# Four-branch gated mixing block with cross-attention and squared-ReLU feed-forward

A Trainium2 kernel in Tile, and a series of changes to it. Each change is traced through the code, then its result is given.

The kernel normalises a 512-row input and runs four branches (pooling, dilated attention, a state-space scan and a spatial gating unit). It gates and merges them, then applies cross-attention to a memory and a feed-forward layer. After the first few, weight chunks are fetched in the sequence of `order` by `fetch`, split by `issue` into a high and a low float32r half on ScalarE and VectorE, and most of them consumed by `chunk`, for three-term matmuls in `mm3`. Elementwise work lives in Python generators in `fore` and `back`; each `tick` calls `pump`, unless told not to, and advances every generator by one step, which interleaves that work with the matmuls in code order. Most temporaries share the 52 slots of `gen`, matmul outputs share eight PSUM banks, most raw chunks share three `wraw` slots, and most split chunks share twelve `whl` slots. Semaphores are derived from the tile accesses, so a read is ordered only behind writes that stand ahead of it in the code.

## The inputs

The reference program's inputs, by name, type and shape:

~~~text
x: float32 [1, 512, 1024]
mem: float32 [1, 256, 1024]
rel_bias: float32 [32, 24]
g_mix_pre: float32 [1, 1024]
g_mix_post: float32 [1, 1024]
w_in: float32 [1, 1024, 10752]
gate_b: float32 [1, 4, 1024]
pool_w: float32 [1, 4, 128, 128]
pool_scale: float32 [1, 512]
a_re: float32 [1, 32, 64]
a_im: float32 [1, 32, 64]
log_dt: float32 [1, 32]
b_re: float32 [1, 32, 64, 16]
b_im: float32 [1, 32, 64, 16]
c_re: float32 [1, 32, 16, 64]
c_im: float32 [1, 32, 16, 64]
d_skip: float32 [1, 512]
w_glu: float32 [1, 512, 512]
b_glu: float32 [1, 512]
sgu_ln_g: float32 [1, 512]
sgu_ln_b: float32 [1, 512]
w_s: float32 [1, 4, 128, 128]
b_s: float32 [1, 4, 128]
w_up: float32 [1, 4, 512, 1024]
w_out: float32 [1, 1024, 1024]
g_x_pre: float32 [1, 1024]
g_x_post: float32 [1, 1024]
g_mem: float32 [1, 1024]
w_cq: float32 [1, 1024, 512]
w_ckv: float32 [1, 1024, 1024]
w_co: float32 [1, 512, 1024]
g_ff_pre: float32 [1, 1024]
g_ff_post: float32 [1, 1024]
w_ff1: float32 [1, 1024, 4096]
w_ff2: float32 [1, 4096, 1024]
~~~

## The kernel

This version passes the check below. Parts that the changes do not touch are left out, as marked.

~~~python
from contextlib import ExitStack
import numpy as np
import concourse.bass as bass
import concourse.tile as tile
from concourse import mybir
from concourse._compat import with_exitstack
F32 = mybir.dt.float32
F32R = mybir.dt.float32r
AF = mybir.ActivationFunctionType
ALU = mybir.AluOpType
P = 128
T = 512
D = 1024
EPS = 1e-6
NEG = -1e30
HEADS = 8
NPAIR = 4
NST = 16
NPRE = 5
DILS = (1, 4, 16)
BANDS = (128, 128, 32)
OFF_POOL = 0
OFF_Q = 512
OFF_K = OFF_Q + 1536
OFF_V = OFF_K + 1536
OFF_SSM = 5120
OFF_SGU = OFF_SSM + 512
OFF_GATE = OFF_SGU + 1024
V_GMIX, V_GMEM, V_GATEB, V_POOLS, V_DSK, V_BGLU, V_ARE, V_AIM, V_LDT = 0, 8, 16, 48, 52, 56, 60, 76, 92
NV = 108
R_MIXPOST, R_XPRE, R_XPOST, R_FFPRE, R_FFPOST, R_LN, R_BS = range(7)
C_ID, C_TRI, C_CNT, C_SEL = 0, 128, 256, 320
NC_ = 320 + 512
INV2PI = float(np.float32(1.0 / (2.0 * np.pi)))
MAGIC = float(np.float32(1.5 * 2.0 ** 23))
# ... lines 36 to 38 left out
PI_LIM = float(np.float32(3.1415925))
HALF_PI = float(np.float32(np.pi / 2))
def chunk_order():
# ... lines 42 to 44 left out
    o += [("L", "w_in", OFF_SGU + 128 * c) for c in range(4)]
    def gates(b):
        r = []
        for cp in range(4):
            r += [("L", "w_in", OFF_GATE + b * D + 128 * c) for c in (2 * cp, 2 * cp + 1)]
            r += [("U", "w_up", b, cp)]
        return r
    o += gates(0)
    o += [("L", "w_in", OFF_SSM + 256), ("L", "w_in", OFF_SSM + 384)]
    o += gates(3)
    for g in range(3):
        o += [("R", "w_in", k, OFF_V + 512 * g) for k in range(4)]
    for hp in range(NPAIR):
        for g in range(3):
            o += [("L", "w_in", OFF_Q + 512 * g + 128 * hp), ("L", "w_in", OFF_K + 512 * g + 128 * hp)]
    ahead = gates(2)
    o += ahead[:2] + [("U", "w_glu", 0, cp) for cp in range(2)] + ahead[3:5] + [ahead[2]] + ahead[5:]
    o += gates(1)
    early = [("P", "w_ff1", 128 * c) for c in range(NPRE)]
    for h in range(2):
        for k in range(4):
            o += [("R", "w_out", k, 512 * h)]
            if (h, k) in ((0, 1), (0, 2), (0, 3)):
                o += [early.pop(0)]
    o += [("L", "w_ckv", 128 * c) for c in range(4)]
    for k in range(4):
        o += [("R", "w_ckv", k, 512)]
    for c in range(4):
        o += [("L", "w_cq", 128 * c)]
        if c in (1, 2):
            o += [early.pop(0)]
    o += [("R", "w_co", k, 512 * h) for k in range(2) for h in range(2)]
    o += [("L", "w_ff1", 128 * c) for c in range(NPRE, 32)]
    o += [("R", "w_ff2", k, 512 * h) for h in range(2) for k in range(16)]
    return o
def host_chunk(w, d):
    if d[0] in "LP":
        return w[:, d[2]:d[2] + 128].reshape(8, 128, 128).transpose(1, 0, 2)
    if d[0] == "U":
        return w[d[2]][:, d[3] * 256:d[3] * 256 + 256].reshape(4, 128, 2, 128).transpose(1, 2, 0, 3)
    return w[d[2] * 256:d[2] * 256 + 256, d[3]:d[3] + 512].reshape(2, 128, 512).transpose(1, 0, 2)
@with_exitstack
def body(ctx: ExitStack, tc: tile.TileContext, xT, xn, memT, wch, vec, rows, cst, biasT, poolw, wsT, bst, cbd, out):
# ... lines 88 to 90 left out
    NGEN = 52
    NBIG = 12
    WB = [NBIG // 2]
    RB = 3
    LA = 3
    PER = 8
    NWARM = 12
    con = ctx.enter_context(tc.tile_pool(name="con", bufs=1))
    wraw = ctx.enter_context(tc.tile_pool(name="wraw", bufs=RB))
    whl = ctx.enter_context(tc.tile_pool(name="whl", bufs=NBIG))
    hp_ = ctx.enter_context(tc.tile_pool(name="hp", bufs=1))
    gen = ctx.enter_context(tc.tile_pool(name="gen", bufs=NGEN))
    sm = ctx.enter_context(tc.tile_pool(name="sm", bufs=24))
    ps = ctx.enter_context(tc.tile_pool(name="ps", bufs=8, space=bass.MemoryType.PSUM))
    act, dve, pool, pe, sp = nc.scalar, nc.vector, nc.gpsimd, nc.tensor, nc.sync
    def G(name, dt=F32, shape=None):
        return gen.tile(shape or [P, 512], dt, name=name, tag="g")
    def S(name, n=16, dt=F32):
        return sm.tile([P, n], dt, name=name, tag="s")
    def bank(name):
        return ps.tile([P, 512], F32, name=name, tag="b")
    def f32(a):
        return a.bitcast(F32)
    def acopy(o, i, scale=1.0):
        act.activation(out=o, in_=i, func=AF.Copy, scale=scale)
    def lo_of(lo, hi, src, scale=1.0):
        if isinstance(scale, float) and scale == 1.0:
            dve.tensor_sub(out=lo, in0=src, in1=f32(hi))
        else:
            dve.scalar_tensor_tensor(out=lo, in0=src, scalar=scale, in1=f32(hi), op0=ALU.mult, op1=ALU.subtract)
    fore, back = [], []
    def tick(ahead=True):
        if ahead:
            pump()
        for q in (fore, back):
            for g in list(q):
                if next(g, "end") == "end":
                    q.remove(g)
    def later(g):
        fore.append(g)
    def now(g):
        if next(g, "end") != "end":
            fore.append(g)
    def finish(g):
        while g in fore or g in back:
            tick()
    def drain():
        while fore:
            tick()
    def split(hi, lo, src, scale=1.0):
        acopy(hi, src, scale)
        yield
        lo_of(lo, hi, src, scale)
        yield
    raws, queue, pre, at = [], [], [], [0, 0, 0, 0]
    def fetch(parts=1):
        raw = wraw.tile([P, 1024], F32, name="wr", tag="wr")
        for i in range(parts):
            c = slice(1024 * i // parts, 1024 * (i + 1) // parts)
            sp.dma_start(out=raw[:, c], in_=wch[at[0]][:, c])
        raws.append(raw)
        at[0] += 1
    def issue(parts=1):
        raw = raws.pop(0)
        if order[at[1]][0] == "P":
            pre.append([])
            for i in range(2):
                c = slice(512 * i, 512 * i + 512)
                hi, lo = G("ph", F32R), G("pl", F32R)
                acopy(hi, raw[:, c])
                dve.tensor_sub(out=lo, in0=raw[:, c], in1=f32(hi))
                pre[-1].append((hi, lo))
            at[1] += 1
            return
        hi = whl.tile([P, 1024], F32R, name="wh", tag="w")
        lo = whl.tile([P, 1024], F32R, name="wl", tag="w")
        for i in range(parts):
            c = slice(1024 * i // parts, 1024 * (i + 1) // parts)
            acopy(hi[:, c], raw[:, c])
            dve.tensor_sub(out=lo[:, c], in0=raw[:, c], in1=f32(hi[:, c]))
        queue.append((hi, lo))
        at[1] += 1
    def pump():
        if at[1] < len(order) and (order[at[1]][0] == "P" or len(queue) < min(LA, WB[0] - at[3])):
            while len(raws) < 1:
                fetch()
            issue()
        while at[0] < min(len(order), at[1] + RB - 1):
            fetch()
    def chunk(*d, keep=0):
        while order[at[2]][0] == "P":
            at[2] += 1
        assert order[at[2]] == d, (order[at[2]], d)
        at[2] += 1
        at[3] = keep
        while not queue:
            pump()
        at[3] = keep + 1
        hi, lo = queue.pop(0)
        v, n = {"L": ("p (k c) -> p k c", {"k": 8}), "U": ("p (c k m) -> p c k m", {"c": 2, "k": 4}),
                "R": ("p (k c) -> p k c", {"k": 2})}[d[0]]
        return hi.rearrange(v, **n), lo.rearrange(v, **n)
    def mm3(o, lh, ll, rh, rl, start, stop):
        pe.matmul(out=o, lhsT=lh, rhs=rh, start=start, stop=False)
        pe.matmul(out=o, lhsT=lh, rhs=rl, start=False, stop=False)
        pe.matmul(out=o, lhsT=ll, rhs=rh, start=False, stop=stop)
    def proj(d, ah, al, n=T):
        wh, wl = chunk(*d)
        b = bank("pj")
        for k in range(8):
            mm3(b[:, :n], wh[:, k], wl[:, k], ah(k), al(k), k == 0, k == 7)
            if k == 3 and n == T:
                tick()
        tick()
        return b
    ct = con.tile([P, NC_], F32, name="ct")
    vt = con.tile([P, NV], F32, name="vt")
    ident = ct[:, C_ID:C_ID + 128]
    ones = con.tile([P, P], F32, name="ones")
    mhalf = con.tile([P, 16], F32, name="mhalf")
    mone = con.tile([P, 16], F32, name="mone")
    econ = con.tile([P, 16], F32, name="econ")
    rs0 = con.tile([P, 4], F32, name="rs0")
    selr = con.tile([16, 512], F32R, name="selr")
    gbh = con.tile([P, 32], F32, name="gbh")
    bgh = con.tile([P, 4], F32, name="bgh")
    hh = hp_.tile([P, 8, T], F32R, name="hh", tag="hh")
    hl = hp_.tile([P, 8, T], F32R, name="hl", tag="hl")
    def kth(t):
        return lambda k: t[:, k]
    def gx(k):
        return vt[:, V_GMIX + k:V_GMIX + k + 1]
    xk = [G("xk") for k in range(8)]
    xh = [G("xh", F32R) for k in range(8)]
    xl = [G("xl", F32R) for k in range(8)]
    PIECES = (slice(0, 256), slice(256, 512), slice(512, 1024))
    four = [[t[:, c] for c in PIECES] for t in (wraw.tile([P, 1024], F32, name="wr", tag="wr") for _ in range(3))]
    g0, g1 = G("wr0"), G("wr1")
    four.append([g0[:, 0:256], g0[:, 256:512], g1])
    sp.dma_start(out=vt, in_=vec)
    for n, c in enumerate(PIECES):
        ks = (2 * n, 2 * n + 1) if n < 2 else (4, 5, 6, 7)
        for j in range(4):
            if j % 2 and j // 2 < len(ks):
                sp.dma_start(out=xk[ks[j // 2]], in_=xT[:, ks[j // 2]])
            sp.dma_start(out=four[j][n], in_=wch[j][:, c])
        for k in ks[2:]:
            sp.dma_start(out=xk[k], in_=xT[:, k])
    at[0] = 4
    sp.dma_start(out=ct, in_=cst)
    dve.memset(ones, 1.0)
    dve.memset(mhalf, -0.5)
    dve.memset(mone, -1.0)
    dve.memset(econ, float(np.float32(np.e)))
    acopy(rs0, ones[:, 0:4])
    wu = bank("wu")
    for _ in range(NWARM):
        pe.matmul(out=wu[:, 0:P], lhsT=ones, rhs=ones, start=True, stop=True)
    def xsplit(k):
        acopy(xh[k], xk[k], gx(k))
        lo_of(xl[k], xh[k], xk[k], gx(k))
    four_hl = [[whl.tile([P, 1024], F32R, name=n, tag="w") for n in ("wh", "wl")] for _ in range(4)]
    for n, c in enumerate(PIECES):
        ks = (2 * n, 2 * n + 1) if n < 2 else (4, 5, 6, 7)
        for j in range(4):
            hi, lo = four_hl[j]
            acopy(hi[:, c], four[j][n])
            if j % 2 == 0 and j // 2 < len(ks):
                xsplit(ks[j // 2])
            dve.tensor_sub(out=lo[:, c], in0=four[j][n], in1=f32(hi[:, c]))
        for k in ks[2:]:
            xsplit(k)
    at[1] = at[2] = 4
    def rstd(o, ss, n, scale):
        v = S("var")
        dve.tensor_scalar(out=v[:, :n], in0=ss, scalar1=scale, scalar2=EPS, op0=ALU.mult, op1=ALU.add)
        pool.tensor_tensor(out=o, in0=v[:, :n], in1=mhalf[:, :n], op=ALU.pow)
    def rstd1(o, ms, e):
        v = S("var")
        pool.tensor_scalar(out=v[:, 0:1], in0=ms, scalar1=e, scalar2=None, op0=ALU.add)
        pool.tensor_tensor(out=o, in0=v[:, 0:1], in1=mhalf[:, 0:1], op=ALU.pow)
    def sums(b, acc, nt):
        for i in range(nt):
            pe.matmul(out=b[:, i:i + 1], lhsT=acc[:, i * P:(i + 1) * P], rhs=ones[:, 0:1], start=True, stop=True)
    def spread(b, nt, rs):
        rstd(rs[:, :nt], b[:, :nt], nt, 1.0 / D)
        dg = G("dg")
        for i in range(nt):
            dve.tensor_scalar(out=dg[:, i * P:(i + 1) * P], in0=ident, scalar1=rs[:, i:i + 1], scalar2=None, op0=ALU.mult)
        return dg
    def spread_mm(r, dg, nt):
        for i in range(nt):
            pe.matmul(out=r[:, i * P:(i + 1) * P], lhsT=ones, rhs=dg[:, i * P:(i + 1) * P], start=True, stop=True)
    mag = con.tile([P, NST], F32, name="mag")
    Mc = con.tile([P, NST, 9], F32, name="Mc")
    Ms = con.tile([P, NST, 9], F32, name="Ms")
    Cp = [G(f"Cp{i}", F32, [P, 8, 2, 32]) for i in range(2)]
    EC = G("EC", F32, [P, NST, 32])
    ES = G("ES", F32, [P, NST, 32])
    def ts(o, a, s1, op0, s2=None, op1=None):
        if s2 is None:
            pool.tensor_scalar(out=o, in0=a, scalar1=s1, scalar2=None, op0=op0)
        else:
            pool.tensor_scalar(out=o, in0=a, scalar1=s1, scalar2=s2, op0=op0, op1=op1)
    def tt(o, a, b, op):
        pool.tensor_tensor(out=o, in0=a, in1=b, op=op)
    MUL, ADD, SUB = ALU.mult, ALU.add, ALU.subtract
    seeded = []
    def ssm_params():
        wk = G("wk", F32, [P, 32, 16])
        ids = iter(range(32))
        def N():
            return wk[:, next(ids)]
        are, aim, ldt = (vt[:, c:c + 16] for c in (V_ARE, V_AIM, V_LDT))
        lre, dt, a, th = N(), N(), N(), N()
# ... lines 306 to 400 left out
    def ssm_u(i, b, r=None, wait=0):
        u = G("u")
        if r is None:
            acopy(u, b)
        else:
            dve.tensor_mul(out=u, in0=b, in1=r)
            yield
        for _ in range(wait):
            yield
        uh, ul = G("uh", F32R), G("ul", F32R)
        acopy(uh, u)
        yield
        dve.tensor_sub(out=ul, in0=u, in1=f32(uh))
        u_t[i] = u
        yield
        for q in range(4):
            s = G("U", F32R, [96, 512])
            sl = slice(32 * q, 32 * q + 32)
            for n, v in enumerate((uh, ul, uh)):
                sp.dma_start(out=f32(s[32 * n:32 * n + 32]), in_=f32(v[sl]))
            ust[4 * i + q] = s
        yield
    hs_ = {}
    def ssm_tile(j):
# ... lines 425 to 447 left out
        U = ust.pop(j)
# ... lines 449 to 480 left out
        yield
        while len(seeded) < 2:
            yield
        y = bank("y")
# ... lines 485 to 498 left out
    def ssm():
        live, wait = [], 10
        j = 0
        while j < NST or live:
            if j < NST and wait <= 0 and j in ust and seeded:
                live.append(ssm_tile(j))
                j += 1
                wait = PER
            wait -= 1
            for g in list(live):
                if next(g, "end") == "end":
                    live.remove(g)
            yield
    def branch():
        return [G(f"bh{k}", F32R) for k in range(4)], [G(f"bl{k}", F32R) for k in range(4)]
    pw = G("pw", F32, [P, 4, 128])
    pa = branch()
    def pool_group(g, b, r, wait):
        w = 2 << g
# ... lines 518 to 530 left out
        dve.tensor_mul(out=cur[:, :16], in0=cur[:, :16], in1=ct[:, C_CNT + 16 * g:C_CNT + 16 * g + 16])
        yield
        dve.tensor_sub(out=p[:, :16], in0=cur[:, :16], in1=s0[:, :16])
        for _ in range(6):
            yield
        o = bank("po")
        pe.matmul(out=o, lhsT=pw[:, g], rhs=p, start=True, stop=True)
        yield
        yield from split(pa[0][g], pa[1][g], o, vt[:, V_POOLS + g:V_POOLS + g + 1])
    def first_four(beside):
        bs = [bank(f"f{j}") for j in range(4)]
        for k in range(8):
            for j in range(4):
                hi, lo = (t[:, P * k:P * k + P] for t in four_hl[j])
                mm3(bs[j], hi, lo, xh[k], xl[k], k == 0, k == 7)
            if k in (5, 6):
                next(beside)
        return bs
    def first(i):
        wh, wl = chunk(*order[i])
        b = bank(f"f{i}")
        for k in range(8):
            mm3(b, wh[:, k], wl[:, k], xh[k], xl[k], k == 0, k == 7)
            if k == 3:
                tick()
        tick()
        return b
    def start():
        acc = [G("acc"), G("acc")]
        for k in range(8):
            sq = acc[k] if k < 2 else G("sq")
            act.activation(out=sq, in_=xk[k], func=AF.Square)
            if k > 1:
                dve.tensor_add(out=acc[k % 2], in0=acc[k % 2], in1=sq)
            if k == 3:
                fetch()
                issue()
        dve.tensor_add(out=acc[0], in0=acc[0], in1=acc[1])
        next(params)
        yield
        sb = bank("ssq")
        sums(sb, acc[0], 4)
        dg = spread(sb, 4, rs0)
        back.append(params)
        yield
        yield
        r = bank("rb")
        spread_mm(r, dg, 4)
        R = G("R")
        acopy(R, r)
        yield
        hk = {}
        def h_(k):
            hk[k] = G("hk")
            dve.scalar_tensor_tensor(out=hk[k], in0=xk[k], scalar=gx(k), in1=R, op0=MUL, op1=MUL)
            acopy(hh[:, k], hk[k])
        def l_(k):
            lo_of(hl[:, k], hh[:, k], hk.pop(k))
        now(ssm_u(0, fb[0], R))
        h_(0)
        yield
        now(ssm_u(1, fb[1], R, 14))
        h_(1)
        l_(0)
        back.append(ssm())
        acopy(selr, ct[0:16, C_SEL:C_SEL + 512])
        yield
        for k in range(2, 9):
            if k < 8:
                h_(k)
            l_(k - 1)
            if 2 <= k < 6:
                while fb[k] is None:
                    yield
                pg.append(pool_group(5 - k, fb[k], R, k * 2))
                now(pg[-1])
            yield
    pg = []
    params = ssm_params()
    next(params)
    st_gen = start()
    fb = [None] * 6
    next(st_gen)
    fb[:4] = first_four(st_gen)
    sp.dma_start(out=pw, in_=poolw)
    back.append(st_gen)
    for i in range(4, 6):
        fb[i] = first(i)
    dve.tensor_scalar(out=gbh, in0=vt[:, V_GATEB:V_GATEB + 32], scalar1=0.5, scalar2=None, op0=MUL)
    dve.tensor_scalar(out=bgh, in0=vt[:, V_BGLU:V_BGLU + 4], scalar1=0.5, scalar2=None, op0=MUL)
    def row(r, n=D, off=0):
        t = [G("row") for _ in range(n // 512)]
        for i, x in enumerate(t):
            sp.dma_start(out=x, in_=rows[r, off + 512 * i:off + 512 * i + 512].partition_broadcast(P))
        return t
    ln = row(R_LN)
    bs_row = row(R_BS, 512)[0]
    wsm = G("wsm", F32, [P, 4, 128])
    sp.dma_start(out=wsm, in_=wsT)
    vf = {}
    def seg(a, i):
        return lambda k: a[:, k, P * i:P * i + P]
    def xseg(a, i):
        return lambda k: a[k][:, P * i:P * i + P]
    def stride4(a, r):
        return lambda k: a[:, k].rearrange("p (l r) -> p r l", r=4)[:, r]
    def natural(descs, cols, sink):
        banks, n = [None] * len(cols), len(descs)
        for c, d in enumerate(descs):
            wh, wl = chunk(*d)
            for i, (ah, al) in enumerate(cols):
                if c == 0:
                    banks[i] = bank("nat")
                for kk in range(2):
                    k = 2 * c + kk
                    mm3(banks[i], ah(k), al(k), wh[:, kk], wl[:, kk], k == 0, k == 2 * n - 1)
                if i % 2 == 1:
                    tick()
                if c == n - 1:
                    later(sink(i, banks[i]))
# ... lines 651 to 664 left out
    natural([("R", "w_in", k, OFF_SGU + 512) for k in range(4)], [(xseg(xh, i), xseg(xl, i)) for i in range(4)], sgu_v)
    finish(st_gen)
    tri = ct[:, C_TRI:C_TRI + 128]
    dve.tensor_mul(out=wsm, in0=wsm, in1=tri.unsqueeze(1).to_broadcast([P, 4, 128]))
    da = branch()
    def sgu_u(c, b):
        ug = G("ug")
        act.activation(out=ug, in_=b, func=AF.Gelu_apprx_tanh)
        yield
        while len(vf) < 4:
            yield
        for _ in range(8 + 3 * c):
# ... lines 677 to 690 left out
    merged = {}
    def gate_pair(bi, cp):
        gt = {}
        def gate(c, b):
            gt[c] = G("gt")
            act.activation(out=gt[c], in_=b, func=AF.Tanh, scale=0.5, bias=gbh[:, 8 * bi + c:8 * bi + c + 1])
            yield
        for c in (2 * cp, 2 * cp + 1):
            later(gate(c, proj(("L", "w_in", OFF_GATE + bi * D + 128 * c), kth(hh), kth(hl))))
        return gt
    def gates(bi, br, last=None, ahead=None):
        bh, bl = br
        for cp in range(4):
            gt = ahead[cp] if ahead and cp < 2 else gate_pair(bi, cp)
            def up(c, b, gt):
                if c not in merged:
                    merged[c] = G(f"mg{c}")
                    dve.scalar_tensor_tensor(out=merged[c], in0=gt[c], scalar=1.0, in1=b, op0=ADD, op1=MUL)
                    yield
                    return
                dve.scalar_tensor_tensor(out=gt[c], in0=gt[c], scalar=1.0, in1=b, op0=ADD, op1=MUL)
                yield
                dve.tensor_add(out=merged[c], in0=merged[c], in1=gt[c])
                yield
                if last:
                    yield from last(c)
            wh, wl = chunk("U", "w_up", bi, cp)
            for cc in range(2):
                b = bank("up")
                for k in range(4):
                    mm3(b, wh[:, cc, k], wl[:, cc, k], bh[k], bl[k], k == 0, k == 3)
                tick()
                later(up(2 * cp + cc, b, gt))
    for g in pg:
        finish(g)
    gates(0, pa)
    for i in (2, 3):
        later(ssm_u(i, proj(("L", "w_in", OFF_SSM + 128 * i), kth(hh), kth(hl))))
    gates(3, da)
    WB[0] = NBIG // 2 - 3
    V = {}
    for g in range(3):
        def sink(i, b, g=g):
            if i % 2 == 0:
                t = whl.tile([P, 1024], F32, name=f"V{g}{i}", tag="w")
                V[g, i], V[g, i + 1] = t[:, 0:512], t[:, 512:1024]
            acopy(V[g, i], b)
            yield
        natural([("R", "w_in", k, OFF_V + 512 * g) for k in range(4)],
                [(seg(hh, i), seg(hl, i)) if g == 0 else (stride4(hh, i), stride4(hl, i)) for i in range(4)], sink)
    att, stats, sums_ = {}, [], {}
    def attention(hp, q, k, bias):
        if hp % 2 == 0:
            stats.append((S("stA", 32), S("stB", 32)))
        stA, stB = stats[hp // 2]
        units = [(h, i) for i in range(4) for h in range(2)]
        Lt, Pt, PTb, PTt = {}, {}, {}, {}
        o_ = {}
        def qk(i):
            lo = 0 if i else 128
            s = slice(P * i, P * i + P)
            for h in range(2):
                Lt[2 * i + h] = bank("L")
            for g in range(3):
                for h in range(2):
                    e = slice(64 * h, 64 * h + 64)
                    L = Lt[2 * i + h]
                    if g == 0:
                        ks = slice(P * (i - 1) + lo, P * (i - 1) + lo + 256)
                        for n, (a, b) in enumerate(((0, 0), (0, 1), (1, 0))):
                            pe.matmul(out=L[:, lo:lo + 256], lhsT=q[0][a][e, s], rhs=k[0][b][e, ks], start=n == 0, stop=n == 2)
                    else:
                        pe.matmul(out=L[:, 128 + 128 * g:256 + 128 * g], lhsT=q[g][e, s], rhs=k[g][e, s], start=True, stop=True)
        def parts(u):
            h, i = units[u]
            for st, sl in ((stA, slice(0 if i else 128, 256)), (stB, slice(256, 512))):
                c = 8 * i + 4 * (hp % 2) + h
                yield sl, st[:, c:c + 1], st[:, c + 2:c + 3]
        def mx(u):
            L, Pm = Lt.pop(u), G("Pm")
            Pt[u] = Pm
            for sl, nm, _ in parts(u):
                dve.tensor_tensor_reduce(out=Pm[:, sl], in0=L[:, sl], in1=bias[units[u][0]][:, sl], scale=-1.0, scalar=1e38,
                                         op0=ADD, op1=ALU.min, accum_out=nm)
        def ex(u):
            Pm = Pt[u]
            for sl, nm, s in parts(u):
                act.activation(out=Pm[:, sl], in_=Pm[:, sl], func=AF.Exp, scale=-1.0, bias=nm, accum_out=s)
        def tr(u):
            Pm = Pt.pop(u)
            b = PTb[u] = bank("PT")
            for s in range(0 if units[u][1] else 128, 512, 128):
                pe.transpose(out=b[:, s:s + 128], in_=Pm[:, s:s + 128], identity=ident)
        def ev(u):
            lo = 0 if units[u][1] else 128
            b, o = PTb.pop(u), G("PTs")
            PTt[u] = o
            if u % 2:
                dve.tensor_copy(out=o[:, lo:], in_=b[:, lo:])
            else:
                acopy(o[:, lo:], b[:, lo:])
        def pv(i):
            if i == 0:
                o_["A"], o_["B"] = bank("oA"), bank("oB")
            o = [PTt.pop(2 * i + h) for h in range(2)]
            s = slice(P * i, P * i + P)
            for n, (O, v) in enumerate((("A", (0, i - 1)), ("A", (0, i)), ("B", (1, i)), ("B", (2, i)))):
                if n == 0 and i == 0:
                    continue
                for h in range(2):
                    e = slice(64 * h, 64 * h + 64)
                    cs = slice(128 * hp + 64 * h, 128 * hp + 64 * h + 64)
                    pe.matmul(out=o_[O][e, s], lhsT=V[v][:, cs], rhs=o[h][:, 128 * n:128 * n + 128],
                              start=n == 0 or n == 2 or (n == 1 and i == 0), stop=n % 2 == 1)
        for t in range(8 + 5):
            if t >= 6 and t % 2 == 0:
                pv((t - 6) // 2)
            for n, step in ((4, ev), (3, tr), (2, ex), (1, mx)):
                if 0 <= t - n < 8:
                    step(t - n)
            if t < 8 and t % 2 == 0:
                qk(t // 2)
            yield
        oAs, oBs = G("oAs"), G("oBs")
        acopy(oAs, o_["A"])
        acopy(oBs.rearrange("c (p r) -> c r p", r=4), o_["B"].rearrange("c (r p) -> c r p", r=4))
        sums_[hp] = oAs, oBs
        if hp % 2:
            yield from join(hp - 1, stA, stB)
    def join(hp, stA, stB):
# ... lines 821 to 833 left out
        A = stA.rearrange("p (n k c) -> p n k c", k=2, c=2)
        B = Bs.rearrange("p (n k c) -> p n k c", k=2, c=2)
# ... lines 836 to 865 left out
        yield
        wr = G("wr", F32R, [16, 512])
        acopy(wr, x3[0:16])
        yield
        for n in range(2):
            oAs, oBs = sums_.pop(hp + n)
            rA, rB = bank("rA"), bank("rB")
            pe.matmul(out=rA, lhsT=selr[:, 256 * n:256 * n + 128], rhs=wr, start=True, stop=True)
            pe.matmul(out=rB, lhsT=selr[:, 256 * n + 128:256 * n + 256], rhs=wr, start=True, stop=True)
            yield
            dve.tensor_mul(out=oAs, in0=oAs, in1=rA)
# ... lines 877 to 881 left out
    def qk_in(o, n, b, g, sc):
        if g == 0:
            o[n] = G("qh", F32R), G("ql", F32R)
            yield from split(*o[n], b, sc)
            return
        t = G("qk")
        o[n] = t
        acopy(t.rearrange("c (r p) -> c p r", r=4), b.rearrange("c (p r) -> c p r", r=4), sc)
        yield
    for hp in range(NPAIR):
# ... lines 892 to 895 left out
        def run(hp=hp, q=q, k=k):
            bias = []
            for h in range(2):
                t = G("bias")
                sp.dma_start(out=t, in_=biasT[2 * hp + h])
                bias.append(t)
            yield
            yield
            yield from attention(hp, q, k, bias)
        back.append(run())
    ahead = [gate_pair(2, 0)]
    while len(gy) < 4:
        tick()
    ga = branch()
    for i in range(4):
        later(split(ga[0][i], ga[1][i], gy[i]))
    tick()
    tick()
    ca = branch()
    def glu(c, b):
        t = G("gl")
        act.activation(out=t, in_=b, func=AF.Tanh, scale=0.5, bias=bgh[:, c:c + 1])
        yield
        dve.scalar_tensor_tensor(out=t, in0=t, scalar=1.0, in1=gy[c], op0=ADD, op1=MUL)
        yield
        yield from split(ca[0][c], ca[1][c], t, 0.5)
    for cp in range(2):
        wh, wl = chunk("U", "w_glu", 0, cp)
        for cc in range(2):
            b = bank("glu")
            for k in range(4):
                mm3(b, wh[:, cc, k], wl[:, cc, k], ga[0][k], ga[1][k], k == 0, k == 3)
            tick()
            later(glu(2 * cp + cc, b))
    ahead.append(gate_pair(2, 1))
    gates(2, ca, ahead=ahead)
    while back:
        tick()
    WB[0] = NBIG // 2
    ba = branch()
    for i in range(4):
        later(split(ba[0][i], ba[1][i], att[i]))
    tick()
    tick()
    mh = [G(f"mh{k}", F32R, [P, 2, 256]) for k in range(4)]
    ml = [G(f"ml{k}", F32R, [P, 2, 256]) for k in range(4)]
    def memk(t):
        return lambda k: t[k // 2][:, k % 2]
    def memseg(t, i):
        return lambda k: t[k // 2][:, k % 2, P * i:P * i + P]
    def mem_norm():
        mk = []
        for kp in range(4):
            t = G("mk", F32, [P, 2, 256])
            sp.dma_start(out=t, in_=memT[:, 2 * kp:2 * kp + 2])
            mk.append(t)
        yield
        sqs = []
        for kp in range(4):
            sq = G("msq", F32, [P, 2, 256])
            act.activation(out=sq, in_=mk[kp], func=AF.Square)
            sqs.append(sq)
            if kp % 2:
                yield
# ... lines 960 to 974 left out
        R = G("R")
# ... lines 976 to 986 left out
    mem_gen = mem_norm()
    back.append(mem_gen)
    mgh = [G(f"mgh{c}", F32R) for c in range(8)]
    mgl = [G(f"mgl{c}", F32R) for c in range(8)]
    gates(1, ba, lambda c: split(mgh[c], mgl[c], merged[c], 0.5))
    x_t = {}
    for i in range(4):
        for h in range(2):
            t = G(f"x{i}{h}")
            sp.dma_start(out=t, in_=xn[:, i, 512 * h:512 * h + 512])
            x_t[i, h] = t
    yg, ssd = {}, {}
    RD = float(D) ** -0.5
    def half_ms(s, h, t):
        act.activation(out=G("sqj"), in_=t, func=AF.Square, scale=RD, accum_out=s[:, h:h + 1])
        if h == 0:
            ts(s[:, 2:3], s[:, 0:1], EPS, ADD)
    def half0(i, b, g_post):
        ssd[i] = S("ss")
        yg[i] = G("yg")
        half_ms(ssd[i], 0, b)
        dve.tensor_mul(out=yg[i], in0=b, in1=g_post[0])
        yield
    def norm1(i, b, g_post):
        s, rs = ssd[i], S("rs")
        half_ms(s, 1, b)
        y1 = G("yg1")
        dve.tensor_mul(out=y1, in0=b, in1=g_post[1])
        rstd1(rs[:, 0:1], s[:, 1:2], s[:, 2:3])
        yield
        for h, y in enumerate((yg.pop(i), y1)):
            dve.scalar_tensor_tensor(out=x_t[i, h], in0=y, scalar=rs[:, 0:1], in1=x_t[i, h], op0=MUL, op1=ADD)
# ... lines 1019 to 1046 left out
    h2h = hp_.tile([P, 8, T], F32R, name="h2h", tag="hh")
    h2l = hp_.tile([P, 8, T], F32R, name="h2l", tag="hl")
    gpost, gpre = row(R_MIXPOST), row(R_XPRE)
    def lk(t, i):
        return lambda k: t[k][:, P * i:P * i + P]
    natural([("R", "w_out", k, 0) for k in range(4)], [(lk(mgh, i), lk(mgl, i)) for i in range(4)], lambda i, b: half0(i, b, gpost))
    ng, nb = [], [None] * 4
    def out_mm(i, c, w):
        if c == 0:
            nb[i] = bank("nat")
        for kk in range(2):
            k = 2 * c + kk
            mm3(nb[i], lk(mgh, i)(k), lk(mgl, i)(k), w[0][:, kk], w[1][:, kk], k == 0, k == 7)
    for c in range(2):
        w = chunk("R", "w_out", c, 512)
        for i in range(4):
            out_mm(i, c, w)
            if i % 2:
                tick()
    held = [chunk("R", "w_out", 2 + c, 512, keep=c) for c in range(2)]
    for i in range(4):
        for c in range(2):
            out_mm(i, 2 + c, held[c])
        tick()
        ng.append(next_h(i, nb[i], gpost, gpre, h2h, h2l, 2))
        now(ng[i])
    kT = [G(f"kT{c}", F32R, [P, 2, 256]) for c in range(4)]
    def kT_in(c, b):
        yield from split(kT[c][:, 0], kT[c][:, 1], b[:, :256])
# ... lines 1076 to 1079 left out
    def vm_in(i, b):
        vm[i] = G(f"vh{i}", F32R), G(f"vl{i}", F32R)
        yield from split(*vm[i], b)
# ... lines 1083 to 1085 left out
    def cross(c, s, b):
# ... lines 1087 to 1092 left out
        L = bank("cL")
# ... lines 1094 to 1110 left out
        tb = bank("cT")
        for m in range(2):
            for ii in range(2):
                pe.transpose(out=tb[:, 256 * m + P * ii:256 * m + P * ii + P], in_=Pm[:, 256 * ii + P * m:256 * ii + P * m + P],
                             identity=ident)
        yield
        ph, pl = G("cph", F32R), G("cpl", F32R)
        acopy(ph, tb)
        lo_of(pl, ph, tb)
        yield
        yield
        o = bank("co")
        for m in range(2):
            vh, vl = (t[:, P * c:P * c + P] for t in vm[m])
            ms = slice(256 * m, 256 * m + 256)
            mm3(o[:, 0:256], vh, vl, ph[:, ms], pl[:, ms], m == 0, m == 1)
        yield
        hs = slice(256 * s, 256 * s + 256)
        acopy(och[c][:, hs], o[:, 0:256])
        lo_of(ocl[c][:, hs], och[c][:, hs], o[:, 0:256])
        yield
    cg = {}
    for cp in range(2):
        held = [chunk("L", "w_cq", 256 * cp + 128 * c, keep=c) for c in range(2)]
        for s in range(2):
            finish(ng[2 * s])
            finish(ng[2 * s + 1])
            for cc in range(2):
                c = 2 * cp + cc
                wh, wl = held[cc]
                b = bank("pj")
                hs = slice(256 * s, 256 * s + 256)
                for k in range(8):
                    mm3(b[:, 0:256], wh[:, k], wl[:, k], h2h[:, k, hs], h2l[:, k, hs], k == 0, k == 7)
                tick()
                cg[c, s] = cross(c, s, b)
                later(cg[c, s])
    h3h = hp_.tile([P, 8, T], F32R, name="h3h", tag="hh")
    h3l = hp_.tile([P, 8, T], F32R, name="h3l", tag="hl")
# ... lines 1150 to 1152 left out
    for s in range(2):
        bb = {}
        for kp in range(2):
# ... lines 1156 to 1159 left out
            for i in (2 * s, 2 * s + 1):
                for h in range(2):
                    if kp == 0:
                        bb[i, h] = bank("nat")
                    wh, wl = held[2 * kp + h]
                    for kk in range(2):
                        k = 2 * kp + kk
                        mm3(bb[i, h], lk(och, i)(k), lk(ocl, i)(k), wh[:, kk], wl[:, kk], k == 0, k == 3)
                    tick(h == 1)
                if kp:
                    now(half0(i, bb[i, 0], gpost))
                    ng.append(next_h(i, bb[i, 1], gpost, gpre, h3h, h3l, 3))
                    now(ng[i])
    NF = 4
    f, fsp = {}, {}
    def ff_in(c, b):
        r, t = G("fr"), G(f"f{c}")
        act.activation(out=r, in_=b, func=AF.Relu)
        yield
        dve.tensor_mul(out=t, in0=r, in1=b)
        yield
        if c < NF:
            fsp[c] = G(f"fh{c}", F32R), G(f"fl{c}", F32R)
            yield from split(*fsp[c], t)
        else:
            f[c] = t
    hb = [bank("pj") for c in range(NPRE)]
    for s in (slice(0, 256), slice(256, 512)):
        for i in range(s.start // P, s.stop // P):
            finish(ng[i])
        for c in range(NPRE):
            for k in range(8):
                wh, wl = (w[:, P * (k % 4):P * (k % 4) + P] for w in pre[c][k // 4])
                mm3(hb[c][:, s], wh, wl, h3h[:, k, s], h3l[:, k, s], k == 0, k == 7)
                if k % 4 == 3:
# ... lines 1195 to 1200 left out
    fh = hp_.tile([P, 8, T], F32R, name="fh", tag="hh")
    fl = hp_.tile([P, 8, T], F32R, name="fl", tag="hl")
    drain()
    done_ = [0]
    def ring(upto):
        while done_[0] < min(64, 2 * upto):
            k = done_[0]
            if k % 32 >= NF:
                acopy(fh[:, k % 8], f[k % 32])
                lo_of(fl[:, k % 8], fh[:, k % 8], f[k % 32])
            done_[0] += 1
    def fk(n, k, i):
        t = fsp[k][n] if k < NF else (fh, fl)[n][:, k % 8]
        return t[:, P * i:P * i + P]
# ... lines 1215 to 1241 left out
def _buckets(n):
    exact = 16
    nf = np.maximum(n, 1).astype(np.float32)
    large = exact + (np.log(nf / exact) / np.log(2048 / exact) * (32 - exact)).astype(np.int32)
    large = np.minimum(large, 31)
    return np.where(n < exact, n, large).astype(np.int32)
# ... lines 1248 to 1257 left out
    def cols(v):
        return v.reshape(-1, P).T
# ... lines 1260 to 1305 left out
def kernel(**inputs):
# ... lines 1307 to 1311 left out
    for k, v in arrays.items():
        feed["in_" + k] = v
        args[k] = nc.dram_tensor("in_" + k, v.shape, F32, kind="ExternalInput").ap()
    out = nc.dram_tensor("out_0_dram", (T, D), F32, kind="ExternalOutput").ap()
# ... lines 1316 to 1320 left out
~~~

## The check

Each version is built for the chip and then run in the instruction-level simulator with its race detector on. The run must end, and the outputs must be finite and agree with the reference within bounds. A version can fail by a data race (a PSUM bank conflict among them), a semaphore race, a deadlock, NaN or inf, wrong values, a read of memory that it has not written, or a refusal by the build. The simulator fills memory that was never written with NaN and refuses most reads of bytes that still belong to an earlier tile. Tile gives a tile its slot at its first write; tiles of one tag take their slots in the order in which the code first writes them, while other ready work may be reordered; a deadlock over slots is found when the kernel is built.

## Change 1, to the kernel above

~~~diff
--- before.py
+++ after.py
@@ -58,7 +58,7 @@
         for g in range(3):
             o += [("L", "w_in", OFF_Q + 512 * g + 128 * hp), ("L", "w_in", OFF_K + 512 * g + 128 * hp)]
     ahead = gates(2)
-    o += ahead[:2] + [("U", "w_glu", 0, cp) for cp in range(2)] + ahead[3:5] + [ahead[2]] + ahead[5:]
+    o += ahead[:2] + [("U", "w_glu", 0, cp) for cp in range(2)] + ahead[2:]
     o += gates(1)
     early = [("P", "w_ff1", 128 * c) for c in range(NPRE)]
     for h in range(2):
@@ -701,7 +701,7 @@
     def gates(bi, br, last=None, ahead=None):
         bh, bl = br
         for cp in range(4):
-            gt = ahead[cp] if ahead and cp < 2 else gate_pair(bi, cp)
+            gt = ahead if cp == 0 and ahead else gate_pair(bi, cp)
             def up(c, b, gt):
                 if c not in merged:
                     merged[c] = G(f"mg{c}")
@@ -903,7 +903,7 @@
             yield
             yield from attention(hp, q, k, bias)
         back.append(run())
-    ahead = [gate_pair(2, 0)]
+    ahead = gate_pair(2, 0)
     while len(gy) < 4:
         tick()
     ga = branch()
@@ -927,7 +927,6 @@
                 mm3(b, wh[:, cc, k], wl[:, cc, k], ga[0][k], ga[1][k], k == 0, k == 3)
             tick()
             later(glu(2 * cp + cc, b))
-    ahead.append(gate_pair(2, 1))
     gates(2, ca, ahead=ahead)
     while back:
         tick()
~~~

The change moves the fetch of the second gate pair of branch 2 back behind the first `w_up` chunk, and passes `gates` one early pair in place of a list of two. Two things are to be checked: whether `order` lists the chunks in the sequence in which `chunk` asks for them, and whether every `ca` half is written by `glu` before the first `w_up` matmul reads it.

`gates(2)` in `chunk_order` yields two `L` chunks and one `U` chunk per `cp`, so `ahead[2:]` begins with `U` 0, then two `L` chunks and `U` 1. The consumers ask in that sequence: `gate_pair(2, 0)` takes two `L` chunks, the glu loop takes two `w_glu` chunks, `gates` takes `U` 0 at `cp == 0`, and `gate_pair(2, 1)` follows at `cp == 1`. The assertion in `chunk` holds.

`glu` needs four steps per `c`: the tanh, the multiply, `acopy` of the high half and `lo_of` of the low half. Each `later(glu(...))` stands behind its own `tick()`, so when the loop ends generators 0 to 3 have had three, two, one and no steps. `ca[0][0]` is written; `ca[1][0]` is not.

At `cp == 0` `gates` now takes `ahead` and goes to `mm3` without a tick. At `k == 0` the first matmul reads `bh[0]`, and the second reads `bl[0]`, which no instruction ahead of it writes. No dependency makes that matmul wait for `lo_of`, and it reads bytes that belonged to earlier tiles.

Verdict: it reads memory that it has not written, or goes out of bounds.

Result: the version read memory that it had not written, or went out of bounds.

~~~text
RuntimeError: Attempt to read data for sbuf tensor bl0_4754 (id: 733) accessed memory that's potentially conflicting with
  - qk_4137 (line 107, id: 644)
  - wr_4656 (line 107, id: 713)
~~~

## Change 2, to the kernel above

This one passes the check and is taken as given; some later changes start from it.

~~~diff
--- before.py
+++ after.py
@@ -58,7 +58,8 @@
         for g in range(3):
             o += [("L", "w_in", OFF_Q + 512 * g + 128 * hp), ("L", "w_in", OFF_K + 512 * g + 128 * hp)]
     ahead = gates(2)
-    o += ahead[:2] + [("U", "w_glu", 0, cp) for cp in range(2)] + ahead[3:5] + [ahead[2]] + ahead[5:]
+    o += ahead[0:2] + ahead[3:5] + [("U", "w_glu", 0, cp) for cp in range(2)] + ahead[6:8]
+    o += [ahead[2], ahead[5], ahead[8]] + ahead[9:]
     o += gates(1)
     early = [("P", "w_ff1", 128 * c) for c in range(NPRE)]
     for h in range(2):
@@ -71,7 +72,7 @@
         o += [("R", "w_ckv", k, 512)]
     for c in range(4):
         o += [("L", "w_cq", 128 * c)]
-        if c in (1, 2):
+        if c in (1, 3):
             o += [early.pop(0)]
     o += [("R", "w_co", k, 512 * h) for k in range(2) for h in range(2)]
     o += [("L", "w_ff1", 128 * c) for c in range(NPRE, 32)]
@@ -224,19 +225,16 @@
     xh = [G("xh", F32R) for k in range(8)]
     xl = [G("xl", F32R) for k in range(8)]
     PIECES = (slice(0, 256), slice(256, 512), slice(512, 1024))
-    four = [[t[:, c] for c in PIECES] for t in (wraw.tile([P, 1024], F32, name="wr", tag="wr") for _ in range(3))]
-    g0, g1 = G("wr0"), G("wr1")
-    four.append([g0[:, 0:256], g0[:, 256:512], g1])
+    pair = [wraw.tile([P, 1024], F32, name="wr", tag="wr") for _ in range(2)]
     sp.dma_start(out=vt, in_=vec)
     for n, c in enumerate(PIECES):
-        ks = (2 * n, 2 * n + 1) if n < 2 else (4, 5, 6, 7)
-        for j in range(4):
-            if j % 2 and j // 2 < len(ks):
-                sp.dma_start(out=xk[ks[j // 2]], in_=xT[:, ks[j // 2]])
-            sp.dma_start(out=four[j][n], in_=wch[j][:, c])
-        for k in ks[2:]:
-            sp.dma_start(out=xk[k], in_=xT[:, k])
-    at[0] = 4
+        for j in range(2):
+            sp.dma_start(out=pair[j][:, c], in_=wch[j][:, c])
+            sp.dma_start(out=xk[2 * n + j], in_=xT[:, 2 * n + j])
+    for k in (6, 7):
+        sp.dma_start(out=xk[k], in_=xT[:, k])
+    at[0] = 2
+    fetch()
     sp.dma_start(out=ct, in_=cst)
     dve.memset(ones, 1.0)
     dve.memset(mhalf, -0.5)
@@ -249,18 +247,16 @@
     def xsplit(k):
         acopy(xh[k], xk[k], gx(k))
         lo_of(xl[k], xh[k], xk[k], gx(k))
-    four_hl = [[whl.tile([P, 1024], F32R, name=n, tag="w") for n in ("wh", "wl")] for _ in range(4)]
+    pair_hl = [[whl.tile([P, 1024], F32R, name=n, tag="w") for n in ("wh", "wl")] for _ in range(2)]
     for n, c in enumerate(PIECES):
-        ks = (2 * n, 2 * n + 1) if n < 2 else (4, 5, 6, 7)
-        for j in range(4):
-            hi, lo = four_hl[j]
-            acopy(hi[:, c], four[j][n])
-            if j % 2 == 0 and j // 2 < len(ks):
-                xsplit(ks[j // 2])
-            dve.tensor_sub(out=lo[:, c], in0=four[j][n], in1=f32(hi[:, c]))
-        for k in ks[2:]:
-            xsplit(k)
-    at[1] = at[2] = 4
+        for j in range(2):
+            hi, lo = pair_hl[j]
+            acopy(hi[:, c], pair[j][:, c])
+            xsplit(2 * n + j)
+            dve.tensor_sub(out=lo[:, c], in0=pair[j][:, c], in1=f32(hi[:, c]))
+    for k in (6, 7):
+        xsplit(k)
+    at[1] = at[2] = 2
     def rstd(o, ss, n, scale):
         v = S("var")
         dve.tensor_scalar(out=v[:, :n], in0=ss, scalar1=scale, scalar2=EPS, op0=ALU.mult, op1=ALU.add)
@@ -537,14 +533,12 @@
         pe.matmul(out=o, lhsT=pw[:, g], rhs=p, start=True, stop=True)
         yield
         yield from split(pa[0][g], pa[1][g], o, vt[:, V_POOLS + g:V_POOLS + g + 1])
-    def first_four(beside):
-        bs = [bank(f"f{j}") for j in range(4)]
+    def first_pair():
+        bs = [bank(f"f{j}") for j in range(2)]
         for k in range(8):
-            for j in range(4):
-                hi, lo = (t[:, P * k:P * k + P] for t in four_hl[j])
+            for j in range(2):
+                hi, lo = (t[:, P * k:P * k + P] for t in pair_hl[j])
                 mm3(bs[j], hi, lo, xh[k], xl[k], k == 0, k == 7)
-            if k in (5, 6):
-                next(beside)
         return bs
     def first(i):
         wh, wl = chunk(*order[i])
@@ -563,10 +557,11 @@
             if k > 1:
                 dve.tensor_add(out=acc[k % 2], in0=acc[k % 2], in1=sq)
             if k == 3:
-                fetch()
                 issue()
         dve.tensor_add(out=acc[0], in0=acc[0], in1=acc[1])
         next(params)
+        yield
+        yield
         yield
         sb = bank("ssq")
         sums(sb, acc[0], 4)
@@ -610,11 +605,11 @@
     next(params)
     st_gen = start()
     fb = [None] * 6
+    fb[0], fb[1] = first_pair()
     next(st_gen)
-    fb[:4] = first_four(st_gen)
     sp.dma_start(out=pw, in_=poolw)
     back.append(st_gen)
-    for i in range(4, 6):
+    for i in range(2, 6):
         fb[i] = first(i)
     dve.tensor_scalar(out=gbh, in0=vt[:, V_GATEB:V_GATEB + 32], scalar1=0.5, scalar2=None, op0=MUL)
     dve.tensor_scalar(out=bgh, in0=vt[:, V_BGLU:V_BGLU + 4], scalar1=0.5, scalar2=None, op0=MUL)
@@ -701,7 +696,7 @@
     def gates(bi, br, last=None, ahead=None):
         bh, bl = br
         for cp in range(4):
-            gt = ahead[cp] if ahead and cp < 2 else gate_pair(bi, cp)
+            gt = ahead[cp] if ahead and cp < len(ahead) else gate_pair(bi, cp)
             def up(c, b, gt):
                 if c not in merged:
                     merged[c] = G(f"mg{c}")
@@ -909,8 +904,7 @@
     ga = branch()
     for i in range(4):
         later(split(ga[0][i], ga[1][i], gy[i]))
-    tick()
-    tick()
+    ahead.append(gate_pair(2, 1))
     ca = branch()
     def glu(c, b):
         t = G("gl")
@@ -927,7 +921,7 @@
                 mm3(b, wh[:, cc, k], wl[:, cc, k], ga[0][k], ga[1][k], k == 0, k == 3)
             tick()
             later(glu(2 * cp + cc, b))
-    ahead.append(gate_pair(2, 1))
+    ahead.append(gate_pair(2, 2))
     gates(2, ca, ahead=ahead)
     while back:
         tick()
@@ -1117,7 +1111,6 @@
         ph, pl = G("cph", F32R), G("cpl", F32R)
         acopy(ph, tb)
         lo_of(pl, ph, tb)
-        yield
         yield
         o = bank("co")
         for m in range(2):
~~~

## Change 3, on top of change 2

~~~diff
--- before.py
+++ after.py
@@ -798,9 +798,11 @@
                     pe.matmul(out=o_[O][e, s], lhsT=V[v][:, cs], rhs=o[h][:, 128 * n:128 * n + 128],
                               start=n == 0 or n == 2 or (n == 1 and i == 0), stop=n % 2 == 1)
         for t in range(8 + 5):
+            if 0 <= t - 3 < 8:
+                tr(t - 3)
             if t >= 6 and t % 2 == 0:
                 pv((t - 6) // 2)
-            for n, step in ((4, ev), (3, tr), (2, ex), (1, mx)):
+            for n, step in ((4, ev), (2, ex), (1, mx)):
                 if 0 <= t - n < 8:
                     step(t - n)
             if t < 8 and t % 2 == 0:
@@ -929,8 +931,6 @@
     ba = branch()
     for i in range(4):
         later(split(ba[0][i], ba[1][i], att[i]))
-    tick()
-    tick()
     mh = [G(f"mh{k}", F32R, [P, 2, 256]) for k in range(4)]
     ml = [G(f"ml{k}", F32R, [P, 2, 256]) for k in range(4)]
     def memk(t):
~~~

The change issues `tr` ahead of `pv` and `ev` in each step of `attention`, and removes the two ticks after the `ba` splits are queued. Two things are to be checked: whether the `PT` banks get their slots in first-write order without a cycle against `ev` and `pv`, and whether every `ba` half is written before the `w_up` matmuls of `gates(1, ba, ...)` read it.

`tr(u)` runs in step `u + 3` and needs `Pm`, finished by `ex(u)` in step `u + 2`, plus one bank. `ev(u)` reads that bank in step `u + 4`, and `pv(i)` in step `2i + 6` pops `PTs` tiles made by step `2i + 5`. So neither `ev(t - 4)` nor `pv` needs `tr(t - 3)`, and `ev` may proceed while `tr` waits for a bank.

`tr` writes no `gen` tile, so the sequence of `PTs` and `Pm` is untouched. Among the first writes of banks, only step 6 changes: `PT` 3 now precedes `oA` and `oB`. Within one `attention` the fullest step is 7, with `L` 6, `L` 7, `PT` 3, `PT` 4, `oA` and `oB`: six of the eight banks, one more than before, and the extra one is freed by an `ev` that needs no bank. No circle forms among `tr`, `ev` and `pv`.

Each `ba` split has two steps, `acopy` and `lo_of`. `gates(1, ba, ...)` begins with `gate_pair(1, 0)`, whose two `proj` calls tick twice each and read `hh` and `hl`, not `ba`. The first `proj` finishes all eight halves before the `w_up` chunk is requested. In `gen` the four `mk` of `mem_norm` now come between the `bh` and the `bl` halves; they are filled by DMA and need nothing but their slots.

Verdict: it passes the check.

Result: the version passed the check.

## Change 4, on top of change 2

~~~diff
--- before.py
+++ after.py
@@ -929,8 +929,6 @@
     ba = branch()
     for i in range(4):
         later(split(ba[0][i], ba[1][i], att[i]))
-    tick()
-    tick()
     mh = [G(f"mh{k}", F32R, [P, 2, 256]) for k in range(4)]
     ml = [G(f"ml{k}", F32R, [P, 2, 256]) for k in range(4)]
     def memk(t):
~~~

The change removes the two ticks that follow the queuing of the four `ba` splits. Two things are to be checked: whether every `ba` half is written before the `w_up` matmuls of `gates(1, ba, ...)` read it, and whether the `gen` tiles of `mem_norm` and of the splits, first written in the new order, can all get slots without a cycle.

The four splits sit in `fore`, and each needs two steps: `acopy` writes `bh`, then `lo_of` writes `bl`. Between queuing and first use, `gates(1, ba, ...)` calls `gate_pair(1, 0)`. Each of its two `proj` calls ticks at `k == 3` and once more at the end, and reads `hh` and `hl`, not `ba`. The first `proj` completes all eight halves; the `mm3` on `bh[k]` and `bl[k]` comes after the second.

`tick` serves `fore` ahead of `back`, so the first-write order in `gen` is four `bh`, four `mk`, four `bl`, then two `msq`. `mk` is filled by DMA from `memT` and needs only its slot; `bl` needs `att` and `bh`, both written earlier.

When `bl` is written, the tiles with readers still to come are eight `mg`, four `att`, four `bh`, four `mk`, the four `bl` and at most two `gt` of branch 2: 26 of 52. The `ca` tiles have all their readers ahead in the code. No slot waits on a later tile, so no circle closes.

Verdict: it passes the check.

Result: the version passed the check.

## Change 5, on top of change 3

~~~diff
--- before.py
+++ after.py
@@ -931,6 +931,8 @@
     ba = branch()
     for i in range(4):
         later(split(ba[0][i], ba[1][i], att[i]))
+    tick()
+    tick()
     mh = [G(f"mh{k}", F32R, [P, 2, 256]) for k in range(4)]
     ml = [G(f"ml{k}", F32R, [P, 2, 256]) for k in range(4)]
     def memk(t):
~~~

The change puts two ticks back between the queuing of the `ba` splits and the declaration of `mh` and `ml`. Two things are to be checked: whether the chunks that `pump` issues on these ticks find `wraw` and `whl` slots that earlier tiles, `V` among them, give up, and whether each `ba` half is written from a finished `att` tile before `gates(1, ba, ...)` reads it.

`WB[0]` is back at 6 and `at[3]` is 1 after the last `U` chunk, so `pump` issues while `len(queue)` is below `min(3, 5)`, one chunk per tick. Three queued pairs, the last `U` pair and the six `V` tiles would be 14 tiles for 12 `whl` slots. But `V` is read only in `pv`, and `while back: tick()` has ended, so every `pv` and the last `w_up` matmuls stand ahead in the code. They need no later chunk, and their eight slots come free; the three pairs need six.

In `wraw`, `at[0] < min(len(order), at[1] + RB - 1)` allows two chunks fetched but not issued, beside one being split. That makes three for `RB = 3`, and the split waits for its own DMA and those `whl` slots.

Each `run` generator has returned before the splits are queued. The first added tick writes the four `bh` halves by `acopy`, the second the four `bl` halves by `lo_of`. `gates(1, ba, ...)` reads them later, behind `gate_pair(1, 0)`; the `mh` and `ml` calls take no slot.

Verdict: it passes the check.

Result: the version passed the check.
